# A change to a kernel

A Trainium2 kernel in Tile for eight cores. Each change is traced through the code before it is run; then its result is given, and at the end why.

## The inputs

From the reference program:

~~~python
D_MODEL = 2048
BATCH = 1
SEQ = 512
DEPTH = 2
GRID_W = 64
CTX_LEN = 256
EPS = 1e-6
CHUNK = 128
A_WIDTH = D_MODEL // 2
A_GROUPS = 8
A_GROUP_DIM = A_WIDTH // A_GROUPS
B_HEADS = 8
B_QK_DIM = 64
B_V_DIM = 2 * B_QK_DIM
B_QK_WIDTH = B_HEADS * 2 * B_QK_DIM
B_WIDTH = B_HEADS * B_V_DIM
Q_BLOCK = 128
ROPE_BASE = 10000.0
C_WIDTH = D_MODEL
C_CONV_W = 31
C_PAD = (C_CONV_W - 1) // 2
A_U_END = A_WIDTH
A_V_END = A_U_END + A_WIDTH
A_G_END = A_V_END + A_WIDTH
B_Q_END = A_G_END + B_QK_WIDTH
B_K_END = B_Q_END + B_QK_WIDTH
B_V_END = B_K_END + B_WIDTH
EVEN_IN = B_V_END + B_WIDTH
EVEN_MIX = A_WIDTH + B_WIDTH
ODD_IN = 3 * C_WIDTH
N_EVEN = (DEPTH + 1) // 2
N_ODD = DEPTH // 2
kernel_name = "hybrid_gmlp_diffattn_conformer_prefix_dit"
_first_inputs = setup_float32
~~~

The reference program's inputs, by name, type and shape, before any split over the cores:

~~~text
x: bfloat16 [1, 512, 2048]
c: bfloat16 [1, 2048]
ctx: bfloat16 [1, 256, 2048]
c_ctx: bfloat16 [2048]
e_norm_g: bfloat16 [1, 2048]
e_ada_w: bfloat16 [1, 2048, 6144]
e_ada_b: bfloat16 [1, 6144]
e_w_in: bfloat16 [1, 2048, 7168]
e_a_vnorm_g: bfloat16 [1, 1024]
e_a_ws: bfloat16 [1, 8, 128, 128]
e_a_bs: bfloat16 [1, 8, 128]
e_b_qnorm_g: bfloat16 [1, 64]
e_b_knorm_g: bfloat16 [1, 64]
e_b_lambda: bfloat16 [1, 4, 64]
e_b_onorm_g: bfloat16 [1, 128]
e_w_out: bfloat16 [1, 2048, 2048]
o_norm_g: bfloat16 [1, 2048]
o_ada_w: bfloat16 [1, 2048, 6144]
o_ada_b: bfloat16 [1, 6144]
o_w_in: bfloat16 [1, 2048, 6144]
o_dw_w: bfloat16 [1, 31, 2048]
o_dw_b: bfloat16 [1, 2048]
o_ln_g: bfloat16 [1, 2048]
o_ln_b: bfloat16 [1, 2048]
o_w_out: bfloat16 [1, 2048, 2048]
~~~

## The kernel

This version passes the check below. Parts that the changes do not touch are left out, as marked.

~~~python
import numpy as np
from concourse import bass, mybir
AF = mybir.ActivationFunctionType
OP = mybir.AluOpType
AX = mybir.AxisListType
BF, F32, F16, I32 = mybir.dt.bfloat16, mybir.dt.float32, mybir.dt.float16, mybir.dt.int32
ALL = ("core_a", "core_b", "hbm")
ENG = {mybir.EngineType.PE, mybir.EngineType.Activation, mybir.EngineType.DVE, mybir.EngineType.Pool, mybir.EngineType.SP}
P = 128
EPS = 1e-6
LAMBDA_INIT = 0.2
def input_shard_spec():
# ... lines 13 to 26 left out
    inv = 10000.0 ** (-np.arange(0, 32, 2, dtype=np.float32) / 32)
# ... lines 28 to 34 left out
def kernel(tc, ins, outs):
    nc = tc.nc
    out = outs[0]
    V, S, T, G = nc.vector, nc.scalar, nc.tensor, nc.gpsimd
    sync = nc.sync
    with (
        tc.tile_pool(name="cst", bufs=1) as cst,
        tc.tile_pool(name="big", bufs=1) as big,
        tc.tile_pool(name="ex", bufs=1) as ex,
        tc.tile_pool(name="wk", bufs=2) as wk,
        tc.psum_pool(name="ps", bufs=2) as ps,
    ):
        def psB(name):
            return ps.tile([P, 2, 512], F32, name=name, tag="B", bufs=2)
        def psS(name, dt=F32):
            n = 512 if dt == F32 else 1024
            return ps.tile([P, n], dt, name=name, tag="s", bufs=4)
        pid = sync.partition_id()
        own = bass.ds(pid * 256, 256)
# ... lines 54 to 56 left out
        def ada_b(dst, src, r0):
            for s in range(3):
                sync.dma_start(out=dst[r0 + 2 * s:r0 + 2 + 2 * s, :],
                               in_=src[0, bass.ds(pid * 256 + s * 2048, 256)].rearrange("(j c) -> j c", c=P))
# ... lines 61 to 63 left out
        xr = [xrt[:, i] for i in range(6)]
        xv = ins["x"][0].rearrange("(i p) d -> i p d", p=P)
        cv_ = ins["ctx"][0].rearrange("(i p) d -> i p d", p=P)
        ada = big.tile([P, 3, 16, 256], BF, name="ada", tag="ada")
        adav = ins["e_ada_w"][0].rearrange("(t p) (s d) -> s p t d", p=P, s=3)
        ident_d = nc.inline_tensor(np.eye(P, dtype=np.float32), name="ident_c")
        rope_d = nc.inline_tensor(rope_tables(), name="rope_c")
        idf = cst.tile([P, P], F32, name="idf")
        V.memset(se[:], 0.0)
# ... lines 73 to 84 stand in the diff
        w0v = ins["e_w_in"][0].rearrange("(t p) (s c) -> t p s c", p=P, s=7)
        w0s = ins["e_w_in"][0].rearrange("(t p) (s c) -> s p t c", p=P, s=7)
        w0b = big.tile([P, 3, 16, P], BF, name="w0b", tag="w0b")
        sb = cst.tile([P, P], BF, name="sb")
        V.memset(sb[:], 0.0)
        rope = cst.tile([P, 4, 2, 64], F32, name="rope")
        wsr = cst.tile([P, P], BF, name="wsr")
        small = [
# ... lines 93 to 99 left out
            (sb[8:10, :], row2(ins["o_norm_g"])),
            (sb[16:18, :], row2(ins["o_ln_g"])),
            (sb[18:20, :], row2(ins["o_ln_b"])),
            (sb[20:22, :], row2(ins["o_dw_b"])),
            (sb[22:23, :], ins["e_a_vnorm_g"][:, :]),
            (sb[32:94, :], ins["o_dw_w"][0].rearrange("k (j c) -> (k j) c", c=P)),
# ... lines 106 to 125 stand in the diff
        a0g = ex.tile([P, 8, 8], F32, name="a0g")
        st0m = ex.tile([P, 4], F32, name="st0m")
        st0g = ex.tile([P, 8, 4], F32, name="st0g")
        yam = ex.tile([P, 512], BF, name="yam")
        yag = ex.tile([P, 8, 512], BF, name="yag")
        ybm = [ex.tile([P, 256], BF, name=f"ybm{h}") for h in range(2)]
# ... lines 132 to 138 left out
        x1g = [ex.tile([P, 8, 512], BF, name=f"x1g{h}") for h in range(2)]
# ... lines 140 to 147 left out
        with tc.manual_schedule(engines=ENG), tc.collective(replica_groups=[list(range(8))], shared_outs=[d[:] for d in dests], sems=16) as cc:
            free_sems = list(cc.sems)
            def gather(dst, src):
                s = free_sems.pop()
                n = cc.remote_dma_broadcast_einops(dst, src[:], remote_sem=s, repeat="R p f -> S p R f")
                cc.wait_inc(s, n, acquire=[dst])
            def rsqrt(dst, src, shape):
                h = wk.tile(shape, F32, name="rs_h", tag="rs_h")
                ti = wk.tile(shape, I32, name="rs_i", tag="rs_i")
                t = wk.tile(shape, F32, name="rs_t", tag="rs_t")
                V.tensor_scalar(ti[:], src.bitcast(I32), 1, None, op0=OP.logical_shift_right)
                V.tensor_scalar(h[:], src, -0.5, None, op0=OP.mult)
                V.tensor_scalar(ti[:], ti[:], -1.0, 1597463007.0, op0=OP.mult, op1=OP.add)
                y = ti[:].bitcast(F32)
                for _ in range(2):
                    V.tensor_tensor(t[:], y, y, op=OP.mult)
                    V.tensor_tensor(t[:], t[:], h[:], op=OP.mult)
                    V.scalar_tensor_tensor(dst, t[:], 1.5, y, op0=OP.add, op1=OP.mult)
                    y = dst
            idb = cst.tile([P, P], BF, name="idb")
            idh = cst.tile([P, P], F16, name="idh")
            V.tensor_copy(idb[:], idf[:])
            V.tensor_copy(idh[:], idf[:])
            onesb = cst.tile([P, P], BF, name="onesb")
            onesf = cst.tile([P, P], F32, name="onesf")
            G.memset(onesb[:], 1.0)
# ... lines 174 to 193 stand in the diff
            T.transpose(pc[:, 0:32], sac[:], idf[0:32, 0:32])
            ch = cst.tile([P, 16, 4], F16, name="ch")
            pcv = pc[:, 0:32].rearrange("p (c t) -> p t c", c=2)
            V.tensor_copy(ch[:, :, 0:2], pcv)
            V.tensor_tensor(ch[:, :, 2:4], pcv, ch[:, :, 0:2], op=OP.subtract)
            psm = psS("psm", BF)
            T.transpose(psm[:, 0:32], se[:], idb[0:32, 0:32])
            sm = cst.tile([P, P], F32, name="sm")
            V.tensor_copy(sm[:, 0:8], psm[:, 0:8])
            def ada_mv(w, s, dst):
                for j in range(2):
# ... lines 205 to 211 stand in the diff
            m0 = cst.tile([P, 4, 2], F32, name="m0")
            pav = pa[:, 0:16].rearrange("p (m c) -> p m c", c=4)
            m0l = cst.tile([P, 4, 2], F32, name="m0l")
            V.tensor_copy(m0l[:], pav[:, :, 2:4])
            V.tensor_tensor(m0[:], pav[:, :, 0:2], m0l[:], op=OP.add)
            a0mv = a0m[:].rearrange("p (s j c) -> p s j c", s=2, j=2)
            for j in range(2):
                V.tensor_scalar(m0[:, j, :], m0[:, j, :], sm[:, 4 + j:5 + j], 1.0, op0=OP.add, op1=OP.add)
# ... lines 220 to 232 stand in the diff
                    gb = bc[:, g * 64:g * 64 + 64]
                    G.tensor_tensor(cg[:, :, g, :], rope[:, :, 0, :], gb.unsqueeze(1).broadcast_to([P, 4, 64]), op=OP.mult)
                    gv_ = gb.rearrange("p (h r f) -> p h r f", h=2, r=2)
                    so = sg[:, :, g, :].rearrange("p i (h r f) -> p i h r f", h=2, r=2)
                    rs = rope[:, :, 1, :].rearrange("p i (h r f) -> p i h r f", h=2, r=2)
# ... lines 238 to 241 left out
                lamt = cst.tile([P, 2, 64], F32, name="lamt")
# ... lines 243 to 245 left out
            bc = cst.tile([P, 512], F32, name="bc")
            bsb = cst.tile([P, P], F32, name="bsb")
            cg = cst.tile([P, 4, 2, 64], F32, name="cg")
            sg = cst.tile([P, 4, 2, 64], F32, name="sg")
            nlam = cst.tile([P, 1], F32, name="nlam")
            def lam_consts(lamt):
                lam2 = cst.tile([P, 2], F32, name="lam2")
                V.tensor_reduce(lam2[:], lamt[:], axis=AX.X, op=OP.add)
# ... lines 254 to 321 stand in the diff
            def src_qk(i):
                if i < 4:
                    return acc(i)[:, 0:256].rearrange("p (g d) -> p g d", d=64), slice(i * 4, i * 4 + 4)
                j = i - 4
                return cx[:, j * 256:j * 256 + 128].rearrange("p (g d) -> p g d", d=64), slice(16 + 2 * j, 18 + 2 * j)
            def ev_sq(i):
                s, sl = src_qk(i)
                n = s.shape[1]
                sq = wk.tile([P, 4, 64], F32, name="sqk", tag="f1k", bufs=7)
# ... lines 331 to 350 stand in the diff
                tq = wk.tile([P, 640], F16, name="tq", tag="tq", bufs=2)
                tqs[i] = tq
                tv = tq[:, 0:512].rearrange("p (g d) -> p g d", d=128)
                if i < 4:
                    Bm = wk.tile([P, 4, 64], F32, name="Bm", tag="f1k", bufs=7)
                    for g in range(2):
                        qv = qn[i][:, 2 * g:2 * g + 2].rearrange("p m (h r f) -> p m h r f", h=2, r=2)
                        bv = Bm[:, 2 * g:2 * g + 2].rearrange("p m (h r f) -> p m h r f", h=2, r=2)
                        sv = sg[:, i, g].rearrange("p (h r f) -> p h r f", h=2, r=2)
# ... lines 360 to 372 left out
            def rope_pe(i):
                tq = tqs[i]
                pq = psS("pq", F16)
                for g in range(0 if i < 4 else 2, 4):
                    T.transpose(pq[:, g * P:(g + 1) * P], tq[:, g * P:(g + 1) * P], idh[:])
                for m in range(2):
                    T.transpose(pq[0:64, (4 + m) * P:(5 + m) * P], tq[:, 512 + m * 64:576 + m * 64], idh[:])
                cs = slice(i * P, (i + 1) * P)
                if i < 4:
                    S.copy(QT[:, :, cs], pq[:, 0:256].rearrange("p (m c) -> p m c", m=2))
                V.tensor_copy(KT[:, :, cs], pq[:, 256:512].rearrange("p (m c) -> p m c", m=2))
# ... lines 384 to 402 stand in the diff
            QT = att[:, 0:1024].rearrange("p (m c) -> p m c", m=2)
# ... lines 404 to 517 stand in the diff
            def gmlp_norm():
                rv = cst.tile([P, 4], F32, name="rv")
                sv0 = cst.tile([P, 4], F32, name="sv0")
                V.tensor_reduce(sv0[:], st0g[:].rearrange("p r i -> p i r"), axis=AX.X, op=OP.add)
                V.tensor_scalar(sv0[:], sv0[:], 1.0 / 1024, EPS, op0=OP.mult, op1=OP.add)
                rsqrt(rv[:], sv0[:], [P, 4])
                G.tensor_tensor(vn[:], gv[:], rv[:].unsqueeze(2).broadcast_to([P, 4, P]), op=OP.mult)
            def gmlp_mix():
                pmx = psS("pmx")
# ... lines 527 to 542 stand in the diff
                V.tensor_tensor(m1[:], pov[:, :, 0], m1l[:], op=OP.add)
                V.scalar_tensor_tensor(a1[:], m1[:, 2:4], 1.0, sm[:, 8:10], op0=OP.add, op1=OP.mult)
                V.tensor_copy(sh1m[:], m1[:, 0:2])
                gather(sh1g[:], sh1m)
# ... lines 547 to 581 stand in the diff
            xoT = late[:, 0:1024].rearrange("p (j c) -> p j c", j=2)
            def odd_gate():
                for j in range(2):
                    V.tensor_scalar(dgt[:, j * P:(j + 1) * P], idf[:], m1[:, 4 + j:5 + j], None, op0=OP.mult)
                pgt = psS("pgt")
                T.matmul(pgt[:, 0:256], lhsT=onesf[:], rhs=dgt[:], start=True, stop=True)
                V.tensor_copy(gtb[:], pgt[:, 0:256])
            def x_own():
                for j in range(2):
                    px = psS("px", BF)
# ... lines 592 to 604 stand in the diff
            for h in range(2):
                hs = slice(h * 256, (h + 1) * 256)
                for j in range(2):
                    js = slice(j * P, (j + 1) * P)
                    for r in range(8):
                        T.matmul(px1[:, j, hs], lhsT=wo0[:, 8 + r, js], rhs=ybg[h][:, r, :], start=False, stop=(r == 7),
                                 skip_group_check=True)
# ... lines 612 to 633 left out
            for i in range(4):
                pr_ = psS("pr_", BF)
# ... lines 636 to 655 stand in the diff
                        T.matmul(dst[:, h * 256:(h + 1) * 256], lhsT=w1[:, s, t, j * P:(j + 1) * P],
                                 rhs=x1g[h][:, t // 2, (t % 2) * 256:(t % 2 + 1) * 256], start=(t == 0), stop=(t == 15))
            yp = [late[:, 9216:9760], late[:, 9760:10304]]
            for j in range(2):
                G.memset(yp[j][:, 0:15], 0.0)
                G.memset(yp[j][:, 527:542], 0.0)
# ... lines 662 to 747 left out
~~~

## The check

Each version is built for the chip and then run in the instruction-level simulator with its race detector on. The run must end, and the outputs must be finite and agree with the reference within bounds. A version can fail by a data race, a semaphore race, a deadlock, NaN or inf, wrong values, a read of memory that it has not written, or a refusal by the build. The simulator fills memory that was never written with NaN and refuses most reads of bytes that still belong to an earlier tile. Tile gives a tile its slot at its first write; tiles of one tag take their slots in the order in which the code first writes them, while other ready work may be reordered; a deadlock over slots is found when the kernel is built.

## Change 1, to the kernel above

~~~diff
--- before.py
+++ after.py
@@ -73,12 +73,11 @@
         sync.dma_start(out=sa[0:16, :], in_=ins["c"][0].rearrange("(t p) -> t p", p=P))
         sync.dma_start(out=sa[16:32, :], in_=ins["c_ctx"].rearrange("(t p) -> t p", p=P))
         sync.dma_start(out=idf[:], in_=ident_d[:, :])
-        sync.dma_start(out=xr[0], in_=xv[0])
         sync.dma_start(out=ada[:, 1], in_=adav[1][:, :, own])
         sync.dma_start(out=ada[:, 0], in_=adav[0][:, :, own])
         sync.dma_start(out=se[0:2, :], in_=row2(ins["e_norm_g"]))
         ada_b(se, ins["e_ada_b"], 2)
-        for i in range(1, 4):
+        for i in range(4):
             sync.dma_start(out=xr[i], in_=xv[i])
         rb = cst.tile([1, 640], BF, name="rb")
         w0a = big.tile([P, 16, 512], BF, name="w0a", tag="w0a")
@@ -106,20 +105,20 @@
         ]
         for t in range(16):
             sync.dma_start(out=w0a[:, t].rearrange("p (s c) -> p s c", s=4), in_=w0v[t][:, 3:7, hd])
+            if t == 3:
+                for i in range(2):
+                    sync.dma_start(out=xr[4 + i], in_=cv_[i])
             if t >= 4 and small:
                 d, sr = small.pop(0)
                 sync.dma_start(out=d, in_=sr)
-            if t == 8:
-                for i in range(2):
-                    sync.dma_start(out=xr[4 + i], in_=cv_[i])
         for d, sr in small:
             sync.dma_start(out=d, in_=sr)
+        ada_b(sb, ins["o_ada_b"], 10)
+        sync.dma_start(out=ada[:, 2], in_=adav[2][:, :, own])
         for s in (1, 0, 2):
             sync.dma_start(out=w0b[:, s], in_=w0s[s][:, :, hd])
-        ada_b(sb, ins["o_ada_b"], 10)
         xo = big.tile([P, 4, 256], BF, name="xo")
         sync.dma_start(out=xo[:], in_=ins["x"][0].rearrange("(i p) d -> p i d", p=P)[:, :, own])
-        sync.dma_start(out=ada[:, 2], in_=adav[2][:, :, own])
         wo0 = big.tile([P, 16, 256], BF, name="wo0")
         sync.dma_start(out=wo0[:], in_=ins["e_w_out"][0].rearrange("(t p) d -> p t d", p=P))
         a0m = ex.tile([P, 8], F32, name="a0m")
@@ -174,20 +173,19 @@
             G.memset(onesf[:], 1.0)
             ssx = cst.tile([P, 6, 2], F32, name="ssx")
             rx = cst.tile([P, 6], F32, name="rx")
-            dhl = [cst.tile([P, P], F16, name=f"dhl{i}") for i in range(6)]
+            xT = big.tile([P, 16, 768], BF, name="xT", tag="hi")
+            def x_T(i):
+                for h in range(2):
+                    pt = psS("pt", BF)
+                    for k in range(8):
+                        t = 8 * h + k
+                        T.transpose(pt[:, k * P:(k + 1) * P], xr[i][:, t * P:(t + 1) * P], idb[:])
+                    (S.copy if h == 0 else V.tensor_copy)(xT[:, 8 * h:8 * h + 8, i * P:(i + 1) * P],
+                                                          pt[:].rearrange("p (t c) -> p t c", c=P))
             def x_stats(i):
-                j1 = wk.tile([P, 1024], BF, name="junk1", tag="f2k", bufs=4)
-                j2 = wk.tile([P, 1024], BF, name="junk2", tag="f2k", bufs=4)
-                S.activation(j1[:], xr[i][:, 0:1024], AF.Square, accum_out=ssx[:, i, 0:1])
-                V.scalar_tensor_tensor(j2[:], xr[i][:, 1024:2048], 1.0, xr[i][:, 1024:2048], op0=OP.mult, op1=OP.mult,
-                                       accum_out=ssx[:, i, 1:2])
-            def x_diag(i0, n):
-                t = wk.tile([P, n], F32, name="xs_t", tag="xs_t")
-                V.tensor_tensor(t[:], ssx[:, i0:i0 + n, 0], ssx[:, i0:i0 + n, 1], op=OP.add)
-                V.tensor_scalar(t[:], t[:], 1.0 / 2048, EPS, op0=OP.mult, op1=OP.add)
-                rsqrt(rx[:, i0:i0 + n], t[:], [P, n])
-                for i in range(n):
-                    V.tensor_scalar(dhl[i0 + i][:], idh[:], rx[:, i0 + i:i0 + i + 1], None, op0=OP.mult)
+                for h in range(2):
+                    j1 = wk.tile([P, 1024], BF, name="junk1", tag="f2k", bufs=4)
+                    S.activation(j1[:], xr[i][:, h * 1024:(h + 1) * 1024], AF.Square, accum_out=ssx[:, i, h:h + 1])
             sac = cst.tile([32, P], F32, name="sac")
             S.activation(sac[:], sa[:], AF.Silu)
             pc = psS("pc")
@@ -205,7 +203,6 @@
                     for t in range(16):
                         T.matmul(dst[:, j * 4:j * 4 + 4], lhsT=w[:, s, t, j * P:(j + 1) * P], rhs=ch[:, t, :],
                                  start=(t == 0), stop=(t == 15))
-            x_stats(0)
             pa = psS("pa")
             ada_mv(ada, 1, pa[:, 0:8])
             ada_mv(ada, 0, pa[:, 8:16])
@@ -220,13 +217,27 @@
                 V.tensor_scalar(a0mv[:, 0, j, :], m0[:, j, :], sm[:, j:j + 1], None, op0=OP.mult)
                 V.tensor_scalar(a0mv[:, 1, j, :], m0[:, 2 + j, :], sm[:, 2 + j:3 + j], None, op0=OP.add)
             gather(a0g[:], a0m)
+            def bcast_rows(vec, name):
+                d = wk.tile([P, 2, 512], BF, name=name + "_d", tag="f2k", bufs=4)
+                vl = wk.tile([P, 4], F32, name=name + "_l", tag="vl")
+                vh = wk.tile([P, 4], BF, name=name + "_h", tag="vh")
+                V.tensor_copy(vh[:], vec[:, 0:4])
+                for i in range(4):
+                    V.tensor_scalar(d[:, 0, i * P:(i + 1) * P], idb[:], vec[:, i:i + 1], None, op0=OP.mult)
+                V.tensor_tensor(vl[:], vec[:, 0:4], vh[:], op=OP.subtract)
+                for i in range(4):
+                    V.tensor_scalar(d[:, 1, i * P:(i + 1) * P], idb[:], vl[:, i:i + 1], None, op0=OP.mult)
+                p = psS(name)
+                for q in range(2):
+                    T.matmul(p[:], lhsT=onesb[:], rhs=d[:, q, :], start=(q == 0), stop=(q == 1))
+                return p
             def bcast_consts():
                 pb = psS("pb")
                 T.matmul(pb[:], lhsT=onesb[0:1, :], rhs=rb[:, 0:512], start=True, stop=True)
                 pb2 = psS("pb2")
                 T.matmul(pb2[:, 0:P], lhsT=onesb[0:1, :], rhs=rb[:, 512:640], start=True, stop=True)
-                V.tensor_copy(bc[:], pb[:])
-                V.tensor_copy(bsb[:], pb2[:, 0:P])
+                S.copy(bc[:], pb[:])
+                S.copy(bsb[:], pb2[:, 0:P])
                 G.tensor_scalar(bc[:, 0:64], bc[:, 0:64], 0.125, None, op0=OP.mult)
                 G.tensor_scalar(bc[:, 384:512], bc[:, 384:512], 1.0 - LAMBDA_INIT, None, op0=OP.mult)
                 for g in range(2):
@@ -254,68 +265,158 @@
                 S.activation(lam2[:], lam2[:], AF.Exp)
                 V.tensor_tensor(nlam[:], lam2[:, 1:2], lam2[:, 0:1], op=OP.subtract)
                 V.tensor_scalar(nlam[:], nlam[:], -LAMBDA_INIT, None, op0=OP.add)
-            x_stats(1)
-            x_stats(2)
-            x_stats(3)
-            x_diag(0, 4)
-            hi = big.tile([P, 16, 512], F16, name="hi", tag="hi")
-            def make_h(t, rows, n, c):
-                pt = psS("pt")
-                for q, i in enumerate(rows):
-                    T.matmul(pt[:, q * P:(q + 1) * P], lhsT=xr[i][:, t * P:(t + 1) * P], rhs=dhl[i][:], start=True, stop=True)
-                r, j = t // 2, t % 2
-                av, sv = a0g[:, r, j * 2 + c:j * 2 + c + 1], a0g[:, r, 4 + j * 2 + c:5 + j * 2 + c]
-                hit = hi[:, t, :] if c == 0 else wk.tile([P, 256], F16, name="hic", tag="hic", bufs=3)[:]
-                lot = wk.tile([P, 512], F16, name="lot", tag="lot", bufs=3)
-                h32 = wk.tile([P, 512], F32, name="h32", tag="f2k", bufs=4)
-                S.activation(hit, pt[:, 0:n], AF.Identity, scale=av, bias=sv)
-                if c == 1 or t % 2 == 1:
-                    V.tensor_scalar(h32[:, 0:n], pt[:, 0:n], av, sv, op0=OP.mult, op1=OP.add)
-                else:
-                    S.activation(h32[:, 0:n], pt[:, 0:n], AF.Identity, scale=av, bias=sv)
-                V.tensor_tensor(lot[:, 0:n], h32[:, 0:n], hit, op=OP.subtract)
-                return hit, lot
+            x_T(0)
+            x_T(1)
+            x_T(2)
+            wring = x1g[0][:].rearrange("p r f -> p (r f)").bitcast(F16)
+            wcr = x1g[1][:].rearrange("p r f -> p (r f)").bitcast(F16)
+            w0bh = w0b[:].bitcast(F16)
+            inv = cst.tile([P, 6], F32, name="inv")
             qa = [psB("qa0"), psB("qa1")]
+            sh4 = cst.tile([P, 16, 4], F16, name="sh4")
             def acc(i):
                 return qa[i // 2][:, i % 2, :]
-            LAG = 5
-            hl = {}
+            def a_of(t, c):
+                r, j = t // 2, t % 2
+                return a0g[:, r, j * 2 + c:j * 2 + c + 1]
+            def wprime(t):
+                o = (t % 4) * 768
+                wh, wl = wring[:, o:o + 512], wring[:, o + 512:o + 768]
+                V.tensor_scalar(wh, w0a[:, t, :], a_of(t, 0), None, op0=OP.mult)
+                V.scalar_tensor_tensor(wl, w0a[:, t, 0:256], a_of(t, 0), wh[:, 0:256], op0=OP.mult, op1=OP.subtract)
+                return wh, wl
+            def wprime_c(t):
+                o = (t % 4) * 384
+                wh, wl = wcr[:, o:o + 256], wcr[:, o + 256:o + 384]
+                S.activation(wh, w0a[:, t, 128:384], AF.Copy, scale=a_of(t, 1))
+                V.scalar_tensor_tensor(wl, w0a[:, t, 128:256], a_of(t, 1), wh[:, 0:128], op0=OP.mult, op1=OP.subtract)
+                return wh, wl
+            def pass_x(t, rows):
+                wh, wl = wp[t]
+                for i in rows:
+                    T.matmul(acc(i), lhsT=xT[:, t, i * P:(i + 1) * P], rhs=wh, start=(t == 0), stop=False)
+                for i in rows:
+                    T.matmul(acc(i)[:, 0:256], lhsT=xT[:, t, i * P:(i + 1) * P], rhs=wl, start=False, stop=False)
+            def pass_c(u):
+                wh, wl = wpc[u]
+                for i in range(2):
+                    xs = xT[:, u, (4 + i) * P:(5 + i) * P]
+                    o = cx[:, i * 256:(i + 1) * 256]
+                    T.matmul(o, lhsT=xs, rhs=wh, start=(u == 0 and i == 0), stop=False, skip_group_check=True)
+                    T.matmul(o[:, 0:128], lhsT=xs, rhs=wl, start=False, stop=False, skip_group_check=True)
+            def sh_w(t, secs):
+                for q in secs:
+                    w = w0a[:, t, q * P:(q + 1) * P] if q < 4 else w0b[:, q - 4, t, :]
+                    T.matmul(pw7[:, q * 4:q * 4 + 4], lhsT=w, rhs=sh4[:, t, :], start=(t == 0 and q == 0), stop=(t == 15),
+                             skip_group_check=True)
+            shc = cst.tile([P, 7, 2], F32, name="shc")
+            shl = cst.tile([P, 7, 2], F32, name="shl")
+            sh3 = cst.tile([P, 7, 2, 3], F16, name="sh3")
+            shr = cst.tile([3, 9 * P], F16, name="shr")
+            ir = cst.tile([3, 6 * P], F16, name="ir")
+            def split3(dst, col, pat):
+                h, l = pat
+                for x in h:
+                    V.tensor_copy(dst(x), col)
+                V.tensor_tensor(dst(l), col, dst(h[0]), op=OP.subtract)
+            def sh_rows(q0, q1, secs, c0):
+                pq = pw7[:, q0 * 4:q1 * 4].rearrange("p (s m c) -> p s m c", m=2, c=2)
+                V.tensor_copy(shl[:, q0:q1], pq[:, :, 1, :])
+                V.tensor_tensor(shc[:, q0:q1], pq[:, :, 0, :], shl[:, q0:q1], op=OP.add)
+                split3(lambda x: sh3[:, q0:q1, :, x], shc[:, q0:q1], ((0, 2), 1))
+                pr = psS("psr", F16)
+                for n, (q, c) in enumerate(secs):
+                    T.transpose(pr[0:3, n * P:(n + 1) * P], sh3[:, q, c, :], idh[:])
+                S.copy(shr[:, c0:c0 + len(secs) * P], pr[0:3, 0:len(secs) * P])
+            def x_rstd():
+                t = wk.tile([P, 6], F32, name="xs_t", tag="xs_t")
+                V.tensor_tensor(t[:], ssx[:, :, 0], ssx[:, :, 1], op=OP.add)
+                V.tensor_scalar(t[:], t[:], 1.0 / 2048, EPS, op0=OP.mult, op1=OP.add)
+                rsqrt(rx[:], t[:], [P, 6])
+                V.tensor_tensor(inv[:], t[:], rx[:], op=OP.mult)
+                i3 = cst.tile([P, 6, 3], F16, name="i3")
+                split3(lambda x: i3[:, :, x], inv[:], ((0, 1), 2))
+                pr = psS("pir", F16)
+                for i in range(6):
+                    T.transpose(pr[0:3, i * P:(i + 1) * P], i3[:, i, :], idh[:])
+                S.copy(ir[:], pr[0:3, 0:6 * P])
+                for lo, n, g, r0 in ((0, 4, 4, 0), (16, 2, 2, 4)):
+                    v = rexp[:, lo:lo + n * g].rearrange("p (i g) -> p i g", g=g)
+                    V.tensor_copy(v, rx[:, r0:r0 + n].unsqueeze(2).broadcast_to([P, n, g]))
+                V.scalar_tensor_tensor(r2e[:], rexp[:], 1.0 / 64, rexp[:], op0=OP.mult, op1=OP.mult)
+                prx = bcast_rows(rx, "prx")
+                S.copy(rxb[:], prx[:])
+            rexp = cst.tile([P, 20], F32, name="rexp")
+            r2e = cst.tile([P, 20], F32, name="r2e")
+            rxb = wcr[:, 1536:2560].bitcast(F32)
+            LAG = 4
+            wp, wpc = {}, {}
             cx = psS("cx")
-            for t in range(2):
-                hl[t] = make_h(t, (0, 1, 2, 3), 512, 0)
+            pw7 = psS("pw7")
+            wp[0] = wprime(0)
+            wp[1] = wprime(1)
+            sh4v = sh4[:].rearrange("p (r j) c -> p r j c", j=2)
+            shg = a0g[:, :, 4:8].rearrange("p r (j c) -> p r j c", c=2)
+            V.tensor_copy(sh4v[:, :, :, 0:2], shg)
+            V.tensor_tensor(sh4v[:, :, :, 2:4], shg, sh4v[:, :, :, 0:2], op=OP.subtract)
             for t in range(16 + LAG):
                 if t + 2 < 16:
-                    hl[t + 2] = make_h(t + 2, (0, 1, 2, 3), 512, 0)
+                    wp[t + 2] = wprime(t + 2)
                 u = t - LAG
                 if -1 <= u < 15:
-                    hl[16 + u + 1] = make_h(u + 1, (4, 5), 256, 1)
-                if t < 16:
-                    hit, lot = hl[t]
+                    wpc[u + 1] = wprime_c(u + 1)
+                if t == 0:
+                    pass_x(0, (0, 1, 2))
+                    x_T(3)
+                    pass_x(0, (3,))
+                elif t < 16:
+                    pass_x(t, (0, 1, 2, 3))
+                if u >= 0:
+                    pass_c(u)
+                if t == 2:
+                    x_T(4)
+                if t == 3:
+                    x_T(5)
+                if t < 6:
+                    x_stats(t)
+                if t == 6:
+                    x_rstd()
+                if t == 7:
+                    lamt = bcast_consts()
+                if t == 8:
+                    lam_consts(lamt)
+                    pw = psS("pw", BF)
+                    T.transpose(pw[:, 0:P], wsr[:], idb[:])
+                    T.transpose(pw[:, P:2 * P], sb[:], idb[:])
+                    wsT = cst.tile([P, P], BF, name="wsT")
+                    S.copy(wsT[:], pw[:, 0:P])
+                    S.copy(sm[:, 8:P], pw[:, P + 8:2 * P])
+                if 4 <= t < 12:
+                    for q in range(2):
+                        sh_w(2 * (t - 4) + q, range(4))
+                if t == 9:
+                    pg = psS("pg")
+                    ada_mv(ada, 2, pg[:, 0:8])
+                    gt0 = cst.tile([P, 2], F32, name="gt0")
+                    pgv = pg[:, 0:8].rearrange("p (j c) -> p j c", c=4)
+                    gtl = cst.tile([P, 2], F32, name="gtl")
+                    V.tensor_tensor(gtl[:], pgv[:, :, 2], sm[:, 6:8], op=OP.add)
+                    V.tensor_tensor(gt0[:], pgv[:, :, 0], gtl[:], op=OP.add)
+                if t == 13:
+                    sh_rows(0, 4, ((0, 0), (1, 0), (2, 0), (3, 0), (1, 1), (2, 1)), 0)
+                if 12 <= t < 16:
+                    for q in range(4):
+                        tt = 4 * (t - 12) + q
+                        sh_w(tt, (5, 4, 6))
+                        S.activation(w0bh[:, :, tt, :], w0b[:, :, tt, :], AF.Copy, scale=a_of(tt, 0))
+                if t == 15:
                     for i in range(4):
-                        rs = slice(i * P, (i + 1) * P)
-                        T.matmul(acc(i), lhsT=hit[:, rs], rhs=w0a[:, t, :], start=(t == 0), stop=False)
-                    for i in range(4):
-                        rs = slice(i * P, (i + 1) * P)
-                        T.matmul(acc(i)[:, 0:256], lhsT=lot[:, rs], rhs=w0a[:, t, 0:256], start=False, stop=(t == 15))
-                if u >= 0:
-                    hit, lot = hl[16 + u]
-                    for i in range(2):
-                        rs = slice(i * P, (i + 1) * P)
-                        o = cx[:, i * 256:(i + 1) * 256]
-                        T.matmul(o, lhsT=hit[:, rs], rhs=w0a[:, u, 128:384], start=(u == 0 and i == 0), stop=False, skip_group_check=True)
-                        T.matmul(o[:, 0:128], lhsT=lot[:, rs], rhs=w0a[:, u, 128:256], start=False, stop=(u == 15), skip_group_check=True)
-                if t == 0:
-                    x_stats(4)
-                if t == 1:
-                    x_stats(5)
-                if t == 2:
-                    x_diag(4, 2)
-                if t == 8:
-                    lamt = bcast_consts()
-                if t == 12:
-                    lam_consts(lamt)
+                        T.matmul(acc(i), lhsT=ir[:, i * P:(i + 1) * P], rhs=shr[:, 0:512], start=False, stop=True)
+            for i in range(2):
+                T.matmul(cx[:, i * 256:(i + 1) * 256], lhsT=ir[:, (4 + i) * P:(5 + i) * P], rhs=shr[:, 512:768], start=False, stop=True,
+                         skip_group_check=True)
             v16 = cst.tile([P, 6, P], F16, name="v16")
-            gbg = cst.tile([P, 4, P], F32, name="gbg")
+            gbg = wcr[:, 2560:3584].bitcast(F32).rearrange("p (i c) -> p i c", i=4)
             ssk = cst.tile([P, 20], F32, name="ssk")
             rk = cst.tile([P, 20], F32, name="rk")
             qn = {}
@@ -331,20 +432,22 @@
                 S.activation(sq[:, 0:n], s, AF.Square)
                 V.tensor_reduce(ssk[:, sl], sq[:, 0:n], axis=AX.X, op=OP.add)
             def ev_rs(sl):
-                V.tensor_scalar(ssk[:, sl], ssk[:, sl], 1.0 / 64, EPS, op0=OP.mult, op1=OP.add)
+                V.tensor_tensor(ssk[:, sl], ssk[:, sl], r2e[:, sl], op=OP.mult)
+                V.tensor_scalar(ssk[:, sl], ssk[:, sl], EPS, None, op0=OP.add)
                 rsqrt(rk[:, sl], ssk[:, sl], [P, sl.stop - sl.start])
+                V.tensor_tensor(rk[:, sl], rk[:, sl], rexp[:, sl], op=OP.mult)
             def ev_qn(i):
                 s, sl = src_qk(i)
                 n = s.shape[1]
-                qn[i] = cst.tile([P, 4, 64], F32, name=f"qn{i}")
+                qn[i] = cst.tile([P, n, 64], F32, name=f"qn{i}")
                 V.tensor_tensor(qn[i][:, 0:n], s, rk[:, sl].unsqueeze(2).broadcast_to([P, n, 64]), op=OP.mult)
             def ev_v(i):
                 if i < 4:
-                    S.copy(v16[:, i, :], acc(i)[:, 256:384])
-                    S.activation(gbg[:, i, :], acc(i)[:, 384:512], AF.Silu)
+                    S.activation(v16[:, i, :], acc(i)[:, 256:384], AF.Copy, scale=rx[:, i:i + 1])
+                    S.activation(gbg[:, i, :], acc(i)[:, 384:512], AF.Silu, scale=rx[:, i:i + 1])
                     G.tensor_tensor(gbg[:, i, :], gbg[:, i, :], bc[:, 384:512], op=OP.mult)
                 else:
-                    S.copy(v16[:, i, :], cx[:, (i - 4) * 256 + 128:(i - 4) * 256 + 256])
+                    S.activation(v16[:, i, :], cx[:, (i - 4) * 256 + 128:(i - 4) * 256 + 256], AF.Copy, scale=rx[:, i:i + 1])
             tqs = {}
             def rope_dve(i):
                 R = wk.tile([P, 4, 64], F32, name="R", tag="f1k", bufs=7)
@@ -384,19 +487,12 @@
                 S.copy(KL[:, :, cs], pq[0:64, 512:768].rearrange("p (m c) -> p m c", m=2))
             ado = big.tile([P, 3, 16, 256], BF, name="ado", tag="ada")
             adov = ins["o_ada_w"][0].rearrange("(t p) (s d) -> s p t d", p=P, s=3)
-            pg = psS("pg")
-            ada_mv(ada, 2, pg[:, 0:8])
-            gt0 = cst.tile([P, 2], F32, name="gt0")
-            pgv = pg[:, 0:8].rearrange("p (j c) -> p j c", c=4)
-            gtl = cst.tile([P, 2], F32, name="gtl")
-            V.tensor_tensor(gtl[:], pgv[:, :, 2], sm[:, 6:8], op=OP.add)
-            V.tensor_tensor(gt0[:], pgv[:, :, 0], gtl[:], op=OP.add)
-            for s in (1, 0, 2):
-                sync.dma_start(out=ado[:, s], in_=adov[s][:, :, own])
             w1 = big.tile([P, 3, 16, 256], BF, name="w1", tag="xr")
             w1v = ins["o_w_in"][0].rearrange("(t p) (s d) -> s p t d", p=P, s=3)
             for s in (0, 1, 2):
                 sync.dma_start(out=w1[:, s], in_=w1v[s][:, :, own])
+            for s in (1, 0, 2):
+                sync.dma_start(out=ado[:, s], in_=adov[s][:, :, own])
             wo1 = big.tile([P, 16, 256], BF, name="wo1", tag="w0b")
             sync.dma_start(out=wo1[:], in_=ins["o_w_out"][0].rearrange("(t p) d -> p t d", p=P))
             att = big.tile([P, 7168], F16, name="att", tag="w0a")
@@ -404,114 +500,132 @@
             prs = [att[:, 4096 + 768 * i:4864 + 768 * i] for i in range(4)]
             KT = att[:, 1024:2560].rearrange("p (m c) -> p m c", m=2)
             KL = att[0:64, 2560:4096].rearrange("p (m c) -> p m c", m=2)
-            def fill(dst, sec, t0, t1):
+            def fill(dst, q, t0, t1):
                 for t in range(t0, t1):
-                    T.matmul(dst[:], lhsT=w0b[:, sec, t, :], rhs=hi[:, t, 0:512], start=(t == 0), stop=(t == 15))
-            for i in range(6):
-                ev_sq(i)
-            ev_rs(slice(0, 20))
+                    T.matmul(dst[:], lhsT=w0bh[:, q - 4, t, :], rhs=xT[:, t, 0:512], start=(t == 0), stop=False)
+                if t1 == 16:
+                    c0 = 768 + (q - 4) * P
+                    T.matmul(dst[:], lhsT=shr[:, c0:c0 + P], rhs=ir[:, 0:512], start=False, stop=True)
             pv = psS("pv")
             for t in range(16):
                 for i in range(4):
-                    T.matmul(pv[:, i * P:(i + 1) * P], lhsT=hi[:, t, i * P:(i + 1) * P], rhs=w0b[:, 1, t, :],
-                             start=(t == 0 and i == 0), stop=(t == 15), skip_group_check=True)
+                    T.matmul(pv[:, i * P:(i + 1) * P], lhsT=xT[:, t, i * P:(i + 1) * P], rhs=w0bh[:, 1, t, :],
+                             start=(t == 0 and i == 0), stop=False, skip_group_check=True)
+            for i in (0, 1, 2, 3, 4, 5):
+                ev_sq(i)
+            ev_rs(slice(0, 20))
+            sh_rows(4, 7, ((4, 0), (5, 0), (6, 0)), 768)
+            for i in range(4):
+                T.matmul(pv[:, i * P:(i + 1) * P], lhsT=ir[:, i * P:(i + 1) * P], rhs=shr[:, 768 + P:768 + 2 * P], start=False, stop=True,
+                         skip_group_check=True)
+            gv = cst.tile([P, 4, P], F32, name="gv")
+            ugm = wring[:, 3072:4096].bitcast(F32)
+            gsq = wk.tile([P, 4, P], F32, name="gsq", tag="f2k", bufs=4)
+            pu = psS("pu")
+            fill(pu, 4, 0, 8)
+            ev_qn(4)
+            rope_dve(4)
             ev_v(4)
             ev_v(5)
+            ev_qn(5)
+            rope_dve(5)
+            rope_pe(4)
+            ev_qn(0)
+            rope_dve(0)
+            fill(pu, 4, 8, 12)
+            rope_pe(5)
+            for i in range(4):
+                S.activation(gv[:, i, :], pv[:, i * P:(i + 1) * P], AF.Gelu, scale=rx[:, i:i + 1])
+                S.activation(gsq[:, i, :], gv[:, i, :], AF.Square, accum_out=st0m[:, i:i + 1])
+            gather(st0g[:], st0m)
+            fill(pu, 4, 12, 16)
+            ev_qn(1)
+            rope_dve(1)
+            rope_pe(0)
+            um = wk.tile([P, 512], F32, name="um", tag="f2k", bufs=4)
+            V.tensor_tensor(um[:], pu[:], rxb[:], op=OP.mult)
+            S.activation(ugm[:], um[:], AF.Gelu)
+            pgl = psS("pgl")
+            fill(pgl, 6, 0, 6)
+            ev_qn(2)
+            rope_dve(2)
+            rope_pe(1)
+            fill(pgl, 6, 6, 12)
+            ev_qn(3)
+            rope_dve(3)
             for i in range(4):
                 ev_v(i)
-            for i in (4, 5, 0, 1, 2, 3):
-                ev_qn(i)
-            rope_dve(4)
-            rope_dve(5)
-            rope_dve(0)
-            pu = psS("pu")
-            fill(pu, 0, 0, 8)
-            rope_pe(4)
-            rope_pe(5)
-            gv = cst.tile([P, 4, P], F32, name="gv")
-            S.activation(gv[:].rearrange("p a b -> p (a b)"), pv[:], AF.Gelu)
-            gsq = wk.tile([P, 4, P], F32, name="gsq", tag="f2k", bufs=4)
-            G.tensor_tensor(gsq[:], gv[:], gv[:], op=OP.mult)
-            rope_dve(1)
-            rope_pe(0)
-            V.tensor_reduce(st0m[:], gsq[:], axis=AX.X, op=OP.add)
-            gather(st0g[:], st0m)
-            fill(pu, 0, 8, 16)
-            ugm = cst.tile([P, 512], F32, name="ugm")
-            rope_pe(1)
-            S.activation(ugm[:], pu[:], AF.Gelu)
-            rope_dve(2)
-            pgl = psS("pgl")
-            fill(pgl, 2, 0, 8)
             rope_pe(2)
-            rope_dve(3)
-            fill(pgl, 2, 8, 16)
+            fill(pgl, 6, 12, 16)
+            sgg = wk.tile([P, 512], F32, name="sgg", tag="f2k", bufs=4)
+            V.tensor_tensor(sgg[:], pgl[:], rxb[:], op=OP.mult)
+            S.activation(sgg[:], sgg[:], AF.Silu)
+            G.tensor_tensor(ugm[:], ugm[:], sgg[:], op=OP.mult)
             rope_pe(3)
-            sgg = wk.tile([P, 512], F32, name="sgg", tag="f2k", bufs=4)
-            S.activation(sgg[:], pgl[:], AF.Silu)
-            G.tensor_tensor(ugm[:], ugm[:], sgg[:], op=OP.mult)
-            pw = psS("pw", BF)
-            T.transpose(pw[:, 0:P], wsr[:], idb[:])
-            T.transpose(pw[:, P:2 * P], sb[:], idb[:])
-            wsT = cst.tile([P, P], BF, name="wsT")
-            V.tensor_copy(wsT[:], pw[:, 0:P])
-            V.tensor_copy(sm[:, 8:P], pw[:, P + 8:2 * P])
-            def scores(qt, m):
+            nl2 = cst.tile([P, 2], F32, name="nl2")
+            G.memset(nl2[:, 0:1], 1.0)
+            G.tensor_copy(nl2[:, 1:2], nlam[:])
+            sums = {}
+            def scores_pe(qt, m):
                 qs = slice(qt * P, (qt + 1) * P)
                 sc = psB("sc")
                 for k0, k1, o in ((0, 512, sc[:, 0, :]), (512, 768, sc[:, 1, 0:256])):
                     T.matmul(o, lhsT=QT[:, m, qs], rhs=KT[:, m, k0:k1], start=True, stop=False)
                     T.matmul(o, lhsT=QT[0:64, m, qs], rhs=KL[:, m, k0:k1], start=False, stop=True)
-                scf = sc[:].rearrange("p a b -> p (a b)")[:, 0:768]
+                return sc[:].rearrange("p a b -> p (a b)")[:, 0:768]
+            def scores_ev(qt, m, scf):
                 nm = wk.tile([P, 1], F32, name="nm", tag="nm", bufs=4)
                 V.tensor_reduce(nm[:], scf, axis=AX.X, op=OP.max, negate=True)
-                pr = prs[(qt * 2 + m) % 4]
-                sums = wk.tile([P, 1], F32, name="sums", tag="sums", bufs=4)
-                S.activation(pr, scf, AF.Exp, bias=nm[:], accum_out=sums[:])
-                return pr, sums
-            def diag_w(sums2):
+                if m == 0:
+                    sums[qt] = wk.tile([P, 2], F32, name="sums", tag="sums", bufs=4)
+                S.activation(prs[(qt * 2 + m) % 4], scf, AF.Exp, bias=nm[:], accum_out=sums[qt][:, m:m + 1])
+            def scores(qt, m):
+                scores_ev(qt, m, scores_pe(qt, m))
+            def diag_w(qt):
                 dg = wk.tile([P, 2, P], F16, name="dg", tag="dg")
+                rc = wk.tile([P, 2], F32, name="rc", tag="rc", bufs=4)
+                V.reciprocal(rc[:], sums[qt][:])
+                V.tensor_tensor(rc[:], rc[:], nl2[:], op=OP.mult)
                 for m in range(2):
-                    rc = wk.tile([P, 1], F32, name="rc", tag="rc", bufs=4)
-                    V.reciprocal(rc[:], sums2[m][:])
-                    if m == 1:
-                        V.tensor_tensor(rc[:], rc[:], nlam[:], op=OP.mult)
-                    V.tensor_scalar(dg[:, m, :], idh[:], rc[:], None, op0=OP.mult)
+                    V.tensor_scalar(dg[:, m, :], idh[:], rc[:, m:m + 1], None, op0=OP.mult)
                 return dg
             osb = {}
             sso = cst.tile([P, 4], F32, name="sso")
             rso = cst.tile([P, 4], F32, name="rso")
-            def mix(qt, pm, dg):
+            eps_t = cst.tile([P, 1], F32, name="eps_t")
+            G.memset(eps_t[:], EPS)
+            PTs = {}
+            def mix(qt, dg):
                 PT = wk.tile([P, 768], F16, name="PT", tag="PT")
-                for k0, k1 in ((0, 4), (4, 6)):
+                PTs[qt] = PT
+                for c in range(2):
                     pp = psS("pp")
-                    for kt in range(k0, k1):
+                    for kt in range(3 * c, 3 * c + 3):
                         for m in range(2):
-                            T.matmul(pp[:, (kt - k0) * P:(kt - k0 + 1) * P], lhsT=pm[m][:, kt * P:(kt + 1) * P], rhs=dg[:, m, :],
-                                     start=(m == 0), stop=(m == 1))
-                    if k0 == 0:
-                        V.tensor_copy(PT[:, 0:512], pp[:])
-                    else:
-                        S.copy(PT[:, 512:768], pp[:, 0:256])
-                return PT
-            def pvmul(qt, PT):
+                            T.matmul(pp[:, (kt - 3 * c) * P:(kt - 3 * c + 1) * P], lhsT=prs[(qt * 2 + m) % 4][:, kt * P:(kt + 1) * P],
+                                     rhs=dg[:, m, :], start=(m == 0), stop=(m == 1))
+                    (V.tensor_copy if c == 0 else S.copy)(PT[:, c * 384:(c + 1) * 384], pp[:, 0:384])
+            def pvmul(qt):
                 po = psS("po")
                 for kt in range(6):
-                    T.matmul(po[:, 0:P], lhsT=PT[:, kt * P:(kt + 1) * P], rhs=v16[:, kt, :], start=(kt == 0), stop=(kt == 5))
+                    T.matmul(po[:, 0:P], lhsT=PTs[qt][:, kt * P:(kt + 1) * P], rhs=v16[:, kt, :], start=(kt == 0), stop=(kt == 5))
                 osb[qt] = wk.tile([P, P], F32, name="osb", tag="osb", bufs=4)
                 oj = wk.tile([P, P], F32, name="oj", tag="oj")
                 S.activation(oj[:], po[:, 0:P], AF.Square, accum_out=sso[:, qt:qt + 1])
                 V.tensor_copy(osb[qt][:], po[:, 0:P])
-            def finish(h):
+            ybs = {}
+            def finish_a(h):
                 sl = slice(2 * h, 2 * h + 2)
-                V.tensor_scalar(sso[:, sl], sso[:, sl], 1.0 / 128, EPS, op0=OP.mult, op1=OP.add)
-                rsqrt(rso[:, sl], sso[:, sl], [P, 2])
+                S.activation(rso[:, sl], sso[:, sl], AF.Ln, scale=1.0 / 128, bias=eps_t[:])
+                S.activation(rso[:, sl], rso[:, sl], AF.Exp, scale=-0.5)
+                for q in range(2):
+                    qt = 2 * h + q
+                    ybs[qt] = wk.tile([P, P], BF, name="yb", tag="yb", bufs=4)
+                    V.scalar_tensor_tensor(ybs[qt][:], osb[qt][:], rso[:, qt:qt + 1], gbg[:, qt, :], op0=OP.mult, op1=OP.mult)
+            def finish_b(h):
                 py = psS("py", BF)
                 for q in range(2):
-                    qt = 2 * h + q
-                    yb = wk.tile([P, P], BF, name="yb", tag="yb")
-                    V.scalar_tensor_tensor(yb[:], osb[qt][:], rso[:, qt:qt + 1], gbg[:, qt, :], op0=OP.mult, op1=OP.mult)
-                    T.transpose(py[:, q * P:(q + 1) * P], yb[:], idb[:])
+                    T.transpose(py[:, q * P:(q + 1) * P], ybs[2 * h + q][:], idb[:])
                 V.tensor_copy(ybm[h][:], py[:, 0:256])
                 gather(ybg[h], ybm[h])
             vn = cst.tile([P, 4, P], F16, name="vn")
@@ -527,16 +641,16 @@
                 for n in range(4):
                     T.matmul(pmx[:, n * P:(n + 1) * P], lhsT=vn[:, n, :], rhs=wsT[:], start=True, stop=True)
                 m2 = wk.tile([P, 4, P], F32, name="m2", tag="f2k", bufs=4)
-                V.scalar_tensor_tensor(m2[:], pmx[:].rearrange("p (n q) -> p n q", n=4), sm[:, 22:23],
-                                       bsb[:].unsqueeze(1).broadcast_to([P, 4, P]), op0=OP.mult, op1=OP.add)
-                V.tensor_tensor(yam[:], m2[:].rearrange("p n q -> p (n q)"), ugm[:], op=OP.mult)
+                S.activation(m2[:], pmx[:].rearrange("p (n q) -> p n q", n=4), AF.Copy, scale=sm[:, 22:23])
+                G.tensor_tensor(m2[:], m2[:], bsb[:].unsqueeze(1).broadcast_to([P, 4, P]), op=OP.add)
+                G.tensor_tensor(yam[:], m2[:].rearrange("p n q -> p (n q)"), ugm[:], op=OP.mult)
                 gather(yag[:], yam)
             m1 = cst.tile([P, 6], F32, name="m1")
             a1 = cst.tile([P, 2], F32, name="a1")
-            def odd_ada():
-                po_ = psS("po_")
-                for s in range(3):
-                    ada_mv(ado, s, po_[:, s * 8:s * 8 + 8])
+            po_ = None
+            def odd_ada(s):
+                ada_mv(ado, s, po_[:, s * 8:s * 8 + 8])
+            def odd_fin():
                 pov = po_[:, 0:24].rearrange("p (m c) -> p m c", c=4)
                 m1l = cst.tile([P, 6], F32, name="m1l")
                 V.tensor_tensor(m1l[:], pov[:, :, 2], sm[:, 10:16], op=OP.add)
@@ -547,35 +661,25 @@
             dgw = big.tile([P, 62, P], BF, name="dgw", tag="hi")
             def taps(k0, k1):
                 for k in range(k0, k1):
-                    if k % 3 == 2:
-                        S.activation(dgw[:, k, :], idb[:], AF.Copy, scale=sm[:, 32 + k:33 + k])
-                    else:
-                        V.tensor_scalar(dgw[:, k, :], idb[:], sm[:, 32 + k:33 + k], None, op0=OP.mult)
-            pms = {}
-            sms = {}
-            for qt in range(5):
-                if qt < 4:
-                    a_ = scores(qt, 0)
-                    b_ = scores(qt, 1)
-                    pms[qt] = (a_[0], b_[0])
-                    sms[qt] = (a_[1], b_[1])
-                if qt == 0:
-                    gmlp_norm()
-                if qt == 1:
-                    gmlp_mix()
-                if qt > 0:
-                    if qt == 1:
-                        dgs = diag_w(sms[0])
-                    PT = mix(qt - 1, pms[qt - 1], dgs)
-                    if qt < 4:
-                        dgs = diag_w(sms[qt])
-                    pvmul(qt - 1, PT)
-                    if qt == 2:
-                        finish(0)
-                    if qt == 3:
-                        odd_ada()
-                    if qt == 4:
-                        finish(1)
+                    G.tensor_scalar(dgw[:, k, :], idb[:], sm[:, 32 + k:33 + k], None, op0=OP.mult)
+            def w0ya(j):
+                for r in range(8):
+                    T.matmul(px1[:, j, :], lhsT=wo0[:, r, j * P:(j + 1) * P], rhs=yag[:, r, :], start=(r == 0), stop=False,
+                             skip_group_check=True)
+            scores(0, 0)
+            scores(0, 1)
+            gmlp_norm()
+            po_ = psS("po_")
+            odd_ada(1)
+            dg = diag_w(0)
+            scores(1, 0)
+            gmlp_mix()
+            taps(0, 4)
+            odd_ada(0)
+            odd_ada(2)
+            mix(0, dg)
+            scores(1, 1)
+            odd_fin()
             late = big.tile([P, 12288], BF, name="late", tag="ada")
             gtb = late[:, 8192:8704].bitcast(F32)
             dgt = late[:, 8704:9216].bitcast(F32)
@@ -592,13 +696,31 @@
                     for i in range(4):
                         T.transpose(px[:, i * P:(i + 1) * P], xo[:, i, j * P:(j + 1) * P], idb[:])
                     V.tensor_copy(xoT[:, j, :], px[:, 0:512])
+            taps(4, 18)
+            pvmul(0)
+            dg = diag_w(1)
+            scores(2, 0)
+            mix(1, dg)
+            scores(2, 1)
+            pvmul(1)
+            dg = diag_w(2)
+            scores(3, 0)
+            mix(2, dg)
+            finish_a(0)
+            scores(3, 1)
+            finish_b(0)
+            taps(18, 36)
+            pvmul(2)
+            px1 = psB("px1")
+            w0ya(0)
+            dg = diag_w(3)
+            mix(3, dg)
+            w0ya(1)
+            pvmul(3)
+            finish_a(1)
             x_own()
-            taps(0, 62)
-            px1 = psB("px1")
-            for j in range(2):
-                js = slice(j * P, (j + 1) * P)
-                for r in range(8):
-                    T.matmul(px1[:, j, :], lhsT=wo0[:, r, js], rhs=yag[:, r, :], start=(r == 0), stop=(r == 7))
+            finish_b(1)
+            taps(36, 62)
             x1b = late[:, 1024:2048].rearrange("p (j c) -> p j c", j=2)
             sqx = late[:, 2048:3072].rearrange("p (j c) -> p j c", j=2)
             pst = psS("pst")
@@ -636,20 +758,6 @@
                 for j in range(2):
                     T.transpose(pr_[:, j * P:(j + 1) * P], x1b[:, j, i * P:(i + 1) * P], idb[:])
                 V.tensor_copy(x1r[:, i, :], pr_[:, 0:256])
-            def bcast_rows(vec, name):
-                d = wk.tile([P, 2, 512], BF, name=name + "_d", tag="f2k", bufs=4)
-                vl = wk.tile([P, 4], F32, name=name + "_l", tag="vl")
-                vh = wk.tile([P, 4], BF, name=name + "_h", tag="vh")
-                V.tensor_copy(vh[:], vec[:])
-                for i in range(4):
-                    V.tensor_scalar(d[:, 0, i * P:(i + 1) * P], idb[:], vec[:, i:i + 1], None, op0=OP.mult)
-                V.tensor_tensor(vl[:], vec[:], vh[:], op=OP.subtract)
-                for i in range(4):
-                    V.tensor_scalar(d[:, 1, i * P:(i + 1) * P], idb[:], vl[:, i:i + 1], None, op0=OP.mult)
-                p = psS(name)
-                for q in range(2):
-                    T.matmul(p[:], lhsT=onesb[:], rhs=d[:, q, :], start=(q == 0), stop=(q == 1))
-                return p
             def proj(dst, s, j):
                 for h in range(2):
                     for t in range(16):
~~~

### Trace

1. The hunks in order.
   - 73: `xr[0]` load moves later.
   - 106: context rows load at `t == 3`; `ada_b(sb, ...)` and `ada[:, 2]` move ahead of `w0b`.
   - 174: `dhl`/`x_diag` go; `xT` (tag "hi", 24576 B) and `x_T` come; stats move to ScalarE.
   - 205: the early `x_stats(0)` goes.
   - 220: `bcast_rows` moves up; two copies go to ScalarE.
   - 254: the projection becomes raw x times scaled weights, with `wring`/`wcr` over `x1g`, new banks `pw7`, `psr`, `pir`, `prx`, and rank-3 shift matmuls.
   - 331: `rexp`/`r2e`/`rx` scaling, smaller `qn`.
   - 384: `pg` moves, DMA order changes.
   - 404: new fill/rope order, attention split, Ln/Exp rstd.
   - 527 to 636: GpSimd mixing, split `odd_ada`, taps, `w0ya`, new main sequence, old `bcast_rows` removed.

2. Loads. Is a byte read that no DMA writes? `for i in range(4)` covers `xr[0..3]` and `xr[4 + i]` covers 4 and 5. `sb` rows 10 to 15 still arrive before the traced transpose of `sb` at t=8. All three `ada` sections are loaded. `w1` now precedes `ado` on the sync queue: `w1` needs `xr` released (last readers `x_T(5)` at t=3 and `x_stats(5)` at t=5), and `ado` needs `ada_mv(ada, 2, ...)` at t=9. Neither waits on later work.

3. `x_T`. `pt` holds 1024 bf16 elements, one bank; k=7 ends at 1024. First trip i=0 writes columns 0:128, last i=5 writes 640:768 of 768. x_T(3) stands before `pass_x(0, (3,))`; x_T(4) and x_T(5) at t=2,3 precede `pass_c(0)` at t=4. Every column is written before it is read.

4. Ring slots. `o = (t % 4) * 768`: t=0 gives 0:768, t=3 gives 2304:3072. At t=2 `wprime(4)` rewrites slot 0, whose readers `pass_x(0)` are earlier in the code and wait on nothing later. `wcr`: slots end at 4*384=1536, `rxb` 1536:2560 (512 fp32), `gbg` 2560:3584 (512 fp32); capacity is 4096. `ugm` is 3072:4096 of `wring`. Disjoint.

5. Could a peer's broadcast into `x1g` overwrite scratch still in use here? The uses of `x1g[0]` end at `G.tensor_tensor(yam[:], ..., ugm[:])`, whose result is sent by `gather(yag[:], yam)`; the weight ring was consumed by Q/K before scores. `rxb` feeds `um` and `sgg`, hence `ugm`, hence `yam`. `gbg` for qt 2,3 is read in `finish_a(1)`, whose `ybs` reach `ybm[1]` and `gather(ybg[h], ybm[h])`. A peer forms px1 from `yag[:, r]` of all r and its half h from `ybg[h][:, r]`, before x1 exists. Each scratch access therefore precedes a message the peer must receive. The sends of x1 are in left-out lines; the printed data flow gives the order.

6. Accumulation flags. Each `acc(i)` owns one bank: start at t=0 over 512 columns, low part without start, final rank-3 matmul over all 512. `cx` starts only at u=0, i=0; the other half finds its bits clear and overwrites. `pw7` starts only at t=0, q=0; when (5,4,6) begin at t=12 those columns have clear bits and overwrite, with no second clear. The Trainium skill states this idiom on its PSUM page: `first_mm` once per bank, disjoint columns. `pv` follows it too.

7. Shift algebra. `sh4` columns are hi x, hi ctx, lo x, lo ctx; `(s m c)` reads lo at m=1, and the sum is right. sh3 rows are (h, l, h); ir rows are (h, h, l); the product is hh + hl + lh. The result is inv*shift, later times rx, and inv = t*rx, about sqrt(t). Offsets: x at 0:512, ctx k,v at 512:768, gmlp at 768:1152 = 9P. `fill` q=4 takes 768, q=6 takes 1024, `pv` takes 896. Indices agree.

8. In-place `w0bh`. At t=12, q=0: `sh_w(0, (5, 4, 6))` reads raw bf16, then ScalarE rewrites [.., 0, :] as fp16 of equal size. Raw `w0b` has no later reader.

9. Rescaling. `ssk * r2e + EPS`, rsqrt, times `rexp` equals rx over the rms of rx*s. `v16`, `gbg`, `gv` use per-token scales on token partitions; `pu`, `pgl` have tokens on the free axis and use `rxb`, whose [*, iP+c] equals rx[c, i]. All correct. Ctx `qn` has n=2; its readers are left out, but only 0:n was ever written.

10. PSUM tag "s", 4 slots. From t=4 `cx` and `pw7` stay open; `pir`, `prx` take the others; `pb`, `pb2` follow after S copies that depend on nothing later. `pw`, `pg`, `psr` drain in turn. After the loop: cx, pw7, pv, psr; `pu` waits for `pw7`, freed by V reads in `sh_rows(4, 7)` behind `ev_rs`, which needs only earlier matmuls. `pq` of rope_pe(4) takes psr's slot. `po_` is open across `pmx` and both `pp`, three slots remaining, until `odd_fin`. No cycle.

11. Tag "B" in the printed lines: qa0, qa1, eight `sc`, `px1`. qa is freed by `ev_v(3)` and the normalisations, before scores. `px1` follows `sc` (3,1). `tq` with 2 slots: 4, 5, pe4, 0, pe5, 1, pe0, 2, pe1, 3; each reuse follows its reader. `prs`: scores(2,0) writes 0 after mix(0); scores(3,0) writes 2 after mix(1). Closed.

12. Does `w0ya(0)` on TensorE stall across cores? It waits for all `yag`; `yam` on GpSimd stands before `taps(0, 4)` and needs no later matmul. `dgw` takes "hi" after the last fill. `late` follows `odd_ada(2)`.

13. Operand rules. GpSimd touches only SBUF (m2, bsb, ugm, dgw, bc). VectorE takes one PSUM input in `shc`, `um`, `sgg`. `AF.Copy` with a tensor scale and mixed bf16/fp16 matmuls appear in the earlier version. `eps_t` is memset before `finish_a`. `po_ = None` is rebound before `odd_ada(1)`. Ln then Exp(-0.5) is a positive-argument rsqrt.

14. Space. Added: 8192 (`xT`), 2304, 1536, 512 (`yb`) and small tiles, about 13 KB. Removed: dhl 1536, ugm 2048, gbg 2048, hic 1536, lot 3072, qn 1024, about 11 KB. Growth is near 2 KB; the total cannot be formed with lines left out.

15. Weighing. No fault was followed to an end. The riskiest access is the scratch in `x1g`, closed by `gather(yag[:], yam)` and `gather(ybg[h], ybm[h])` standing before any peer's x1. Residual risk lies in the collective's treatment of locally written shared outputs and in space. The forecast is that the version should pass.

Verdict before the run: it passes the check (chance of passing: 76 in 100).

### Result

The version passed the check.

## Why change 1 passed

A near version failed with a data race:

~~~text
concourse.bass_interp.WorkerRaceCondition: Worker process crashed during simulation: 1 (exit code 1), 2 (exit code 1), 3 (exit code 1), 4 (exit code 1), 5 (exit code 1), 6 (exit code 1), 7 (exit code 1)
Worker 1 raised bass_rust.RaceCondition: Multi-core race on x1g0_194: prior op issued by core 0, current op issued by core 7 (detected on core 0)
WRITE(x1g0_194) without proper synchronization with prior op READ(x1g0_194) which is core 0 DVE instruction #229, but this WRITE is only synchronized with core 0 DVE instructions through #221.
[cut]
~~~

From that version to this one:

~~~diff
--- before.py
+++ after.py
@@ -417,5 +417,5 @@
                          skip_group_check=True)
             v16 = cst.tile([P, 6, P], F16, name="v16")
-            gbg = wring[:, 3072:4096].bitcast(F32).rearrange("p (i c) -> p i c", i=4)
+            gbg = wcr[:, 2560:3584].bitcast(F32).rearrange("p (i c) -> p i c", i=4)
             ssk = cst.tile([P, 20], F32, name="ssk")
             rk = cst.tile([P, 20], F32, name="rk")
@@ -520,5 +520,5 @@
                          skip_group_check=True)
             gv = cst.tile([P, 4, P], F32, name="gv")
-            ugm = wcr[:, 2560:3584].bitcast(F32)
+            ugm = wring[:, 3072:4096].bitcast(F32)
             gsq = wk.tile([P, 4, P], F32, name="gsq", tag="f2k", bufs=4)
             pu = psS("pu")
~~~

The change puts scratch inside the broadcast destinations `x1g`, which peers write remotely. It could break most easily where a peer's x1 half arrives while this core still reads the scratch.

The printed loop adds `rhs=ybg[h][:, r, :]` only into columns `hs`. So half 0 of x1 needs every core's `yag` and `ybg[0]`, while half 1 needs every core's `yag` and `ybg[1]`. The lines that send x1 are left out; that half h lands in `x1g[h]` follows from the readers `rhs=x1g[h][...]`.

`gbg` for qt 2 and 3 is last read in `finish_a(1)`, ahead of `gather(ybg[h], ybm[h])` with h=1. It is safe only in `x1g[1]`, which `wcr[:, 2560:3584]` gives. `ugm` is last read for `yam`, ahead of `gather(yag[:], yam)`, which both halves need, so it may stand in `x1g[0]`.

The near version swapped the two. Its message names `x1g0`, a write by core 7, and core 0's DVE read #229, with synchronization only through #221. Counted in the printed order after `V.tensor_copy(ybm[h][:], py[:, 0:256])` with h=0, VectorE has one instruction in `pvmul(2)`, four in `diag_w(3)`, one in `mix(3)` and one in `pvmul(3)`. The eighth is the first `V.scalar_tensor_tensor` of `finish_a(1)`, which reads `gbg`, and eight is the distance from #221 to #229. `cc.wait_inc`, as called here, holds no engine; it delays later uses of the buffers in `acquire=`, and half 0 of x1 does not use `ybg[1]`, so core 7 could send half 0 without `ybg[1]`.

The rule comes from code and message: a remote write must be ordered after the local read.

The trace in hindsight. The forecast was right. Step 5 decided it: it ends the uses of `x1g[0]` at `yam`, follows `gbg` to `ybm[1]`, and says half h is formed from `ybg[h]`. It never says outright that `gbg` is safe only because step 4 places it in `x1g[1]`.

Step 15 is false in "standing before any peer's x1": the h=1 gather stands only before half 1 of x1; half 0 needs `yag` and `ybg[0]`. By that wording the near version would also have been safe, yet it raced.

Step 5 rested on left-out x1 sends, and step 14 could not total the space. The pass settles both doubts of step 15 for the build and simulator: locally written destinations and space. It settles nothing about the chip.

To carry over. When scratch is placed in a buffer that peers later broadcast into, check for each half that the scratch's last local read precedes a message which that same half's sender must have received.
